# A change to a kernel

A Trainium2 kernel in raw Bass. Each change is traced through the code before it is run; then its result is given, and at the end why.

## The inputs

From the reference program:

~~~python
D_MODEL = 1024
BATCH = 1
SEQ = 256
DEPTH = 1
DEC_BATCH = 8
DEC_SEQ = 1
PAST_LEN = 256
PAGE_SIZE = 128
HEAD_DIM = 64
NSA_HEADS = 8
NSA_KV_HEADS = 2
NSA_GROUP = NSA_HEADS // NSA_KV_HEADS
CMP_BLOCK = 32
CMP_STRIDE = 16
CMP_HIDDEN = 256
SEL_BLOCK = 64
N_SEL = 8
WINDOW = 512
NSA_Q_BLOCK = 64
MOBA_HEADS = 8
MOBA_BLOCK = 256
MOBA_TOPK = 3
MOBA_Q_BLOCK = 32
N_EXPERTS = 32
TOP_K = 4
D_FF = D_MODEL
SWIGLU_LIMIT = 7.0
SWIGLU_ALPHA = 1.702
MOE_BLOCK = 128
ROPE_THETA = 10000.0
EPS = 1e-6
NEG = -1e30
POS_BIG = 1e30
kernel_name = 'nsa_moba_gated_hybrid_moe_step'
~~~

The reference program's inputs, by name, type and shape:

~~~text
x_prompt: float32 [1, 256, 1024]
x_sample: float32 [8, 1, 1024]
cache_nsa_cmp_k: float32 [20, 128, 2, 64]
cache_nsa_cmp_v: float32 [20, 128, 2, 64]
cache_nsa_sel_k: float32 [20, 128, 2, 64]
cache_nsa_sel_v: float32 [20, 128, 2, 64]
cache_nsa_win_k: float32 [8, 256, 2, 64]
cache_nsa_win_v: float32 [8, 256, 2, 64]
cache_moba_k: float32 [20, 128, 8, 64]
cache_moba_v: float32 [20, 128, 8, 64]
page_table: int32 [8, 2]
norm_attn: float32 [1024]
w_in: float32 [1024, 4888]
g_qa: float32 [64]
g_ka: float32 [3, 64]
g_kc: float32 [64]
cmp_pos_k: float32 [32, 64]
cmp_w1_k: float32 [2048, 256]
cmp_w2_k: float32 [256, 64]
cmp_pos_v: float32 [32, 64]
cmp_w1_v: float32 [2048, 256]
cmp_w2_v: float32 [256, 64]
g_qb: float32 [64]
g_kb: float32 [64]
w_up_a: float32 [512, 1024]
w_up_b: float32 [512, 1024]
w_out: float32 [1024, 1024]
norm_ffn: float32 [1024]
w_router: float32 [1024, 32]
b_router: float32 [32]
w_gu: float32 [32, 1024, 2048]
b_gu: float32 [32, 2048]
w_down: float32 [32, 1024, 1024]
b_down: float32 [32, 1024]
~~~

## The kernel

This version passes the check below. Parts that the changes do not touch are left out, as marked.

~~~python
from contextlib import ExitStack
import numpy as np
import concourse.bass as bass
from concourse import mybir
F32 = mybir.dt.float32
I32 = mybir.dt.int32
BF16 = mybir.dt.bfloat16
U32 = mybir.dt.uint32
ALU = mybir.AluOpType
ACT = mybir.ActivationFunctionType
X = mybir.AxisListType.X
P = 128
D = 1024
KC = D // P
SEQ = 256
DB = 8
TOK = SEQ + DB
NT = 3
ROWS = [P, P, DB]
PAGE = 128
N_PAGES = 2
HD = 64
HALF = HD // 2
NSA_H, NSA_G, GRP = 8, 2, 4
MOBA_H = 8
KVA = NSA_G * HD
NC = 15
CST_R = 16
HID = 256
NEXP, TOPK = 32, 4
CAP = 64
ROUNDS = -(-TOK // CAP)
TWICE = 2
PASSES = NEXP + 1
EPS = 1e-6
BIG = 1e30
LIMIT, ALPHA = 7.0, 1.702
# ... lines 38 to 45 stand in the diff
    parts = {}
    parts["ident"] = np.eye(P)
    pos = np.zeros((P, NT))
    pos[:, 0], pos[:, 1], pos[:, 2] = p, p + P, SEQ
    half = HD // 2
    inv = (np.float32(10000.0) ** (-np.arange(half, dtype=np.float32) / np.float32(half))).astype(np.float32)
    ang = pos.astype(np.float32)[:, :, None] * inv
    cos, sin = np.cos(ang.astype(np.float32)), np.sin(ang.astype(np.float32))
# ... lines 54 to 91 left out
    at, cols = {}, 0
    for name, a in parts.items():
        n = int(np.prod(a.shape[1:]))
        at[name] = (cols, a.shape[1:])
        cols += n
    packed = np.concatenate([np.asarray(a, np.float32).reshape(P, -1) for a in parts.values()], 1)
    return at, np.ascontiguousarray(packed, dtype=np.float32)
def build(nc, t, const_at, const_w):
    ctx = ExitStack()
    with ctx:
        total = 53200
        arena = ctx.enter_context(nc.sbuf_tensor("arena", [P, total], F32))
        banks = ctx.enter_context(nc.psum_tensor("banks", [P, 8, 512], F32))
        def sem(name):
            return ctx.enter_context(nc.semaphore(name))
        dve_chain, chained = sem("dve_chain"), [0]
        def settle(ins):
            ins.then_inc(dve_chain, 1)
            chained[0] += 1
            nc.vector.wait_ge(dve_chain, chained[0])
        taken = [0]
        def at(offset, *dims):
            n = int(np.prod(dims))
            assert offset + n <= total, (offset, n)
            v = arena[:, offset:offset + n]
            if len(dims) == 1:
                return v
            names = "abcd"[:len(dims)]
            return v.rearrange(f"p ({' '.join(names)}) -> p {' '.join(names)}",
                               **{k: d for k, d in zip(names[1:], dims[1:])})
# ... lines 122 to 130 left out
        cst = take(const_w)
        moe_at = taken[0]
        xnT = take(KC, TOK)
        blk_at = region(2 * 1536 + 1536)
        v_sel, v_win = take(NT, KVA), take(NT, KVA)
        v_moba = take(NT, 512)
        g_nsa = take(NT, 24)
        qaT, qbT, kbT = take(4, TOK), take(4, TOK), take(4, TOK)
        ksT, kwT = take(TOK), take(TOK)
        kcT = take(NC + 120)
        small = take(64)
        out_at = region(2 * 4 * TOK)
        k_at = region(19 * P * 2)
        d_at = region(2 * 9 * 256 + 2 * 540)
        assert taken[0] <= total, taken[0]
        def const(name):
            c, shape = const_at[name]
# ... lines 148 to 151 left out
        ident, cos, sin = const("ident"), const("cos"), const("sin")
# ... lines 153 to 156 left out
        def rows_item(src, chunks, width):
            view = src.rearrange("(c p) n -> p c n", p=P)
# ... lines 159 to 166 left out
        ring_in = [sem(f"ring_in{s}") for s in range(RING)]
        ring_count = [0] * RING
        landed = {}
        def load_item(eng, n):
            s = n % RING
            if items[n] == "up_a":
                for g in range(NSA_G):
                    dst = ring[64 * g:64 * g + 64, s, :].rearrange("p (c n) -> p c n", c=4)
                    eng.dma_start(dst, up_a[g]).then_inc(ring_in[s], 16)
                ring_count[s] += 32
            else:
                dst, src = items[n](s)
                eng.dma_start(dst, src).then_inc(ring_in[s], 16)
                ring_count[s] += 16
            landed[n] = ring_count[s]
        def slot(n, chunks):
            width = SLOT // chunks
            return ring[:, n % RING, 0:chunks * width].rearrange("p (c n) -> p c n", c=chunks)
        def promise():
            count = [0] * RING
            for n, item in enumerate(items):
                count[n % RING] += 32 if item == "up_a" else 16
# ... lines 189 to 195 stand in the diff
            if group not in stored:
# ... lines 197 to 227 stand in the diff
                    act.wait_ge(mean_done, 1)
                    nc.scalar.activation(rstd, rstd, ACT.Sqrt).then_inc(root_done, 1)
                    for c in range(1, KC, 2):
                        act.wait_ge(turned, c + 1)
# ... lines 232 to 440 stand in the diff
        c_final, c_kept, c_zero, small_in, prompt_in = sem("c_final"), sem("c_kept"), sem("c_zero"), sem("small_in"), sem("prompt_in")
        rT = [at(k_at + 2432 * i, 19, P) for i in range(2)]
        hidden = [at(d_at + 4608 + 540 * i, 2, NSA_G, 9 * NC) for i in range(2)]
        w2 = [at(blk_at + 128 * i, 2, HD) for i in range(2)]
        pos_rows = [at(blk_at + 256 + P * i, P) for i in range(2)]
        pre, cube, bend = ([at(blk_at + 512 + 1080 * a + 270 * i, 270) for i in range(4)] for a in range(3))
        kc_rows = at(blk_at + 3752, 2, P)
        kc_sq, kc_ss = at(blk_at + 4008, 2 * P), at(blk_at + 4264, 4)
        vcZ, vc_rows = at(k_at + 4096, 4, P), at(k_at + 4608, 2, P)
        pieces = [(0, NC, 0), (1, 120, 9 - 8)]
        GELU_C = float(np.sqrt(2.0 / np.pi))
# ... lines 452 to 473 stand in the diff
                    if job < 2:
                        mm = nc.tensor.transpose(banks[:, job % 4, 0:CST_R], pos_rows[job][0:CST_R, :], ident[0:CST_R, 0:CST_R])
# ... lines 476 to 482 stand in the diff
                    pe.wait_ge(ring_in[(6 + i) % RING], landed[6 + i])
                    for e in range(2):
                        pe.wait_ge(c_out[e], [6, 10][i])
                    for m in range(2):
                        for r in range(CST_R):
                            first = CST_R * (r % 8) + r // 8
# ... lines 489 to 508 left out
            def copies(eng, copy, e):
                for job in range(e, 20, 2):
                    eng.wait_ge(c_turned, job + 1)
                    if job < 2:
                        eng.wait_ge(c_zero, 1)
                        pairs = rT[job][:, 18, :].rearrange("p (r c) -> p c r", c=CST_R)
                        copy(pairs[:, 0:2, :], banks[:, job % 4, 0:CST_R].rearrange("p (c r) -> p c r", r=8)).then_inc(c_out[e], 1)
                    else:
                        i, q = divmod(job - 2, 9)
                        pairs = rT[i][:, 2 * q:2 * q + 2, :].rearrange("p a (r c) -> p a c r", c=CST_R)
                        copy(pairs, banks[:, job % 4, 0:2 * P].rearrange("p (a c r) -> p a c r", a=NSA_G, r=8)).then_inc(c_out[e], 1)
# ... lines 520 to 535 left out
            def _(dve):
                copies(dve, nc.vector.tensor_copy, 1)
                for k in range(4):
                    dve.wait_ge(hid_done, k + 1)
                    bank = banks[:, 4 + k, :]
# ... lines 541 to 544 left out
                for k in range(4):
                    dve.wait_ge(h_chain, k + 1)
                    view = lambda a, g: a.rearrange("p (s g c) -> p s g c", s=9, g=NSA_G)[:, :, g, :]
# ... lines 548 to 556 left out
                sq = kc_sq.rearrange("p (a d) -> p a d", d=HD)
# ... lines 558 to 563 left out
                nc.vector.tensor_tensor(x, x, head_gain[:, 6, :].unsqueeze(1).broadcast_to([P, 4, HD]), ALU.mult).then_inc(c_normed, 1)
# ... lines 565 to 577 left out
        slot_in = [sem(f"cache_slot{i}") for i in range(3)]
        q_spread, k_turned, k_out, qk_done = sem("q_spread"), sem("k_turned"), [sem("k_out_act"), sem("k_out_dve")], sem("qk_done")
        gate_e, gate_done, gate_rows, d_min, d_exp = (sem("d_" + x) for x in ("ge", "gd", "gr", "min", "exp"))
        d_prob, d_turned, d_kept, pv_done, o_out, o_turned, o_kept = (sem("d_" + x) for x in ("prob", "turned", "kept", "pv", "oout", "oturned", "okept"))
        K_NAMES = ("cache_nsa_sel_k", "cache_nsa_win_k", "cache_moba_k")
        V_NAMES = ("cache_nsa_sel_v", "cache_nsa_win_v", "cache_moba_v")
# ... lines 584 to 592 stand in the diff
                        if q - 3 < DB:
                            sp.wait_ge(k_turned, 3 * (q - 3) + 3)
                        else:
                            sp.wait_ge(pv_done, q - 3 - DB + 1)
                    dst, arrived = cache[q % 3], slot_in[q % 3]
                    for g in range(N_PAGES):
                        page = sp.value_load(pages[0:1, 2 * b + g:2 * b + g + 1], min_val=0, max_val=t["cache_moba_k"].shape[0] - 1)
                        sp.dma_start(dst[:, P * g:P * g + P], t[names[0]][page].rearrange("p h d -> p (h d)")).then_inc(arrived, 16)
                        sp.dma_start(dst[:, 512 + 512 * g:1024 + 512 * g], t[names[2]][page].rearrange("p h d -> p (h d)")).then_inc(arrived, 16)
# ... lines 602 to 604 left out
            def _(pool):
                nc.gpsimd.memset(at(d_at, 1728), 0.0).then_inc(q_spread, 1)
                nc.gpsimd.memset(at(d_at + 2368, 808), 0.0).then_inc(q_spread, 1)
            @block.tensor
            def _(pe):
                def turn_keys(b):
                    pe.wait_ge(slot_in[b % 3], 80 * (b // 3 + 1))
                    for k in range(3):
                        job = 3 * b + k
# ... lines 614 to 940 left out
        g_done, g_sig, up_done, up_scaled, merged, out_done, out_added, x_in = (sem("m_" + x) for x in ("g", "sig", "up", "scaled", "merged", "out", "added", "x"))
# ... lines 942 to 956 left out
        bias = at(m_at, 3 * D)
        bias_parts = at(m_at + 3 * D, 3 * D // 2).bitcast(BF16)
        SPLIT = 3 * NEXP
        with nc.Block() as block:
# ... lines 961 to 1030 left out
            def _(dve):
# ... lines 1032 to 1046 left out
                for j in range(4):
                    nc.vector.tensor_copy(at(k_at, D)[0:DB, 256 * j:256 * j + 256], banks[32 * j:32 * j + DB, 4, 0:256]).then_inc(out_added, 1)
                dve.wait_ge(out_added, 8)
                nc.vector.tensor_tensor(h[0:DB, 2, :], h[0:DB, 2, :], at(k_at, D)[0:DB, :], ALU.add).then_inc(out_added, 1)
        free = [(d_at + 3 * D, total), (m_at, m_at + 3 * D), (m_at + 3 * D + 3 * D // 2, out_at - 64), (blk_at + 3 * D, m_at), (out_at, k_at - 16)]
# ... lines 1052 to 1054 left out
            a, b = free[k]
            free[k] = (a + n, b)
            return at(a, *dims)
        def etake_bf16(rows, *dims):
            n = int(np.prod(dims))
            names = "abcd"[:len(dims)]
# ... lines 1061 to 1067 stand in the diff
        acc = etake(KC, TOK)
        TAIL = 64 + DB
        tail_rows = xn2[:, 2, :]
        w_router, b_router = etake(KC, NEXP), etake(NEXP)
        logits, top8, top_f, gate4 = etake(NT, NEXP), etake(NT, 8), etake(NT, 8), etake(NT, 8)
# ... lines 1073 to 1082 left out
        S = {n: sem("e_" + n) for n in names}
        r_in, r_done, r_exp, r_counted, r_max = (sem("r_" + x) for x in ("in", "done", "exp", "counted", "max"))
        r_cast, r_left, r_tail_left, r_copied = sem("r_cast"), sem("r_left"), sem("r_tail_left"), sem("r_copied")
# ... lines 1086 to 1101 left out
                        nc.tensor.matmul(banks[:, 1, NEXP * i:NEXP * i + NEXP], const("before") if k == i else ones, chosen[:, k, :], start=(k == 0), stop=(k == i))
# ... lines 1103 to 1177 left out
        BG, BU, BX, BT, BA, BY, BS = 0, 1, 2, 3, 4, 5, 6
# ... lines 1179 to 1383 left out
                nc.tensor.matmul(banks[:, 7, 0:1], const("before"), over[:, 1:2], start=True, stop=True).then_inc(l_found, 1)
                gate_up(pe, 0, 0, 0)
                pe.wait_ge(l_wanted, 2)
                nc.tensor.matmul(banks[:, 7, 1:2], const("before"), over[:, 3:4], start=True, stop=True)
# ... lines 1388 to 1602 left out
    for name, shape in _OUTPUTS:
# ... lines 1604 to 1607 left out
~~~

## The check

Each version is built for the chip and then run in the instruction-level simulator with its race detector on. The run must end, and the outputs must be finite and agree with the reference within bounds. A version can fail by a data race, a semaphore race, a deadlock, NaN or inf, wrong values, a read of memory that it has not written, or a refusal by the build. The simulator fills memory that was never written with NaN and refuses most reads of bytes that still belong to an earlier tile.

## Change 1, to the kernel above

~~~diff
--- before.py
+++ after.py
@@ -38,8 +38,8 @@
 QSCALE = -(HD ** -0.5)
 SLOT = 4096
 RING = 6
-BLOCK_AT = [0, 512, 1024, 1304, 1816, 2328]
-BLOCK_W = [512, 512, 280, 512, 512, 512]
+BLOCK_AT = [512, 1024, 0, 1304, 1816, 2328]
+BLOCK_W = [512, 280, 512, 512, 512, 512]
 GATES_AT = 2840
 def constants():
     p = np.arange(P)
@@ -189,7 +189,7 @@
                 landed[n] = count[n % RING]
             return count
         dense_count = promise()
-        const_in, rows_in, vec_in = sem("const_in"), sem("rows_in"), sem("vec_in")
+        const_in, vec_in = sem("const_in"), sem("vec_in")
         pages_in, ffn_gain_in = sem("pages_in"), sem("ffn_gain_in")
         stored, store_count = {}, {}
         def store(eng, dst, src, group):
@@ -197,31 +197,16 @@
                 stored[group], store_count[group] = sem(f"stored_{group}"), 0
             eng.dma_start(dst, src).then_inc(stored[group], 16)
             store_count[group] += 16
-        def norm_phase(tag, src, dst, gain, scratch, first):
-            sq_done, mean_done, root_done = sem(tag + "sq"), sem(tag + "mean"), sem(tag + "root")
-            scaled = sem(tag + "scaled")
-            turned, copied = sem(tag + "turned"), sem(tag + "copied")
+        def norm_phase(src, dst, gain, scratch):
+            sq_done, mean_done, root_done = sem("n2_sq"), sem("n2_mean"), sem("n2_root")
+            scaled, turned, copied = sem("n2_scaled"), sem("n2_turned"), sem("n2_copied")
             sumsq, rstd = small[:, 0:3], small[:, 4:7]
-            cleared = sem(tag + "cleared") if first else None
             with nc.Block() as block:
                 @block.sync
                 def _(sp):
-                    if not first:
-                        sp.dma_start(gain, t["norm_ffn"].partition_broadcast(P)).then_inc(ffn_gain_in, 16)
-                    if first:
-                        sp.wait_ge(cleared, 1)
-                        sp.dma_start(src[:, 0:2, :], t["x_prompt"].rearrange("a (t p) d -> p (a t) d", p=P)).then_inc(rows_in, 16)
-                        sp.dma_start(src[0:DB, 2, :], t["x_sample"].rearrange("a b d -> (a b) d")).then_inc(rows_in, 16)
-                        sp.dma_start(gain, t["norm_attn"].partition_broadcast(P)).then_inc(vec_in, 16)
-                        sp.dma_start(cst, t["const"]).then_inc(const_in, 16)
-                        for i, v in enumerate([t["g_qa"], t["g_ka"][0], t["g_ka"][1], t["g_ka"][2], t["g_qb"], t["g_kb"], t["g_kc"]]):
-                            sp.dma_start(head_gain[:, i, :], v.partition_broadcast(P)).then_inc(vec_in, 16)
-                        for n in range(RING):
-                            load_item(sp, n)
+                    sp.dma_start(gain, t["norm_ffn"].partition_broadcast(P)).then_inc(ffn_gain_in, 16)
                 @block.scalar
                 def _(act):
-                    if first:
-                        act.wait_ge(rows_in, 32)
                     for i in range(NT):
                         nc.scalar.activation(scratch, src[:, i, :], ACT.Square, accum_out=sumsq[:, i:i + 1]).then_inc(sq_done, 1)
                         act.wait_ge(sq_done, i + 1)
@@ -232,209 +217,326 @@
                         nc.scalar.copy(xnT[:, c, :], banks[:, c, 0:TOK]).then_inc(copied, 1)
                 @block.vector
                 def _(dve):
-                    if first:
-                        nc.vector.memset(src[:, 2, :], 0.0).then_inc(cleared, 1)
-                        dve.wait_ge(vec_in, 16 * 8)
-                    else:
-                        dve.wait_ge(ffn_gain_in, 16)
+                    dve.wait_ge(ffn_gain_in, 16)
                     dve.wait_ge(sq_done, NT)
                     nc.vector.tensor_scalar(rstd, sumsq, 1.0 / D, EPS, ALU.mult, ALU.add).then_inc(mean_done, 1)
                     dve.wait_ge(root_done, 1)
                     settle(nc.vector.reciprocal(rstd, rstd))
-                    if not first:
-                        settle(nc.vector.memset(dst[:, 2, :], 0.0))
+                    settle(nc.vector.memset(dst[:, 2, :], 0.0))
                     for i in range(NT):
-                        r = P if first else ROWS[i]
+                        r = ROWS[i]
                         nc.vector.scalar_tensor_tensor(dst[0:r, i, :], src[0:r, i, :], rstd[0:r, i:i + 1], gain[0:r, :], ALU.mult, ALU.mult).then_inc(scaled, 1)
-                    if first:
-                        for i in (0, 4):
-                            settle(nc.vector.tensor_scalar(head_gain[:, i, :], head_gain[:, i, :], QSCALE, None, ALU.mult))
                     for c in range(0, KC, 2):
                         dve.wait_ge(turned, c + 1)
                         nc.vector.tensor_copy(xnT[:, c, :], banks[:, c, 0:TOK]).then_inc(copied, 1)
                 @block.tensor
                 def _(pe):
-                    if first:
-                        pe.wait_ge(const_in, 16)
                     pe.wait_ge(scaled, NT)
                     for c in range(KC):
                         for i in range(NT):
                             r = ROWS[i]
                             mm = nc.tensor.transpose(banks[:, c, P * i:P * i + r], dst[0:r, i, P * c:P * c + P], ident[0:r, 0:r])
                         mm.then_inc(turned, 1)
-        head_gain = at(out_at, 7, HD)
-        x_at = k_at
-        norm_phase("n1_", at(x_at, NT, D), at(x_at, NT, D), at(d_at, D), at(d_at + D, D), True)
-        proj_done, proj_evac, sq_done, ss_done = sem("proj_done"), sem("proj_evac"), sem("p_sq"), sem("p_ss")
-        ms_done, root_done, rope_done, v_copied = sem("p_ms"), sem("p_root"), sem("p_rope"), sem("p_vcopied")
+        head_gain, gain = at(out_at, 7, HD), at(out_at + 448, D)
+        xdT = at(out_at + 1472, KC, 32)
+        x = at(k_at, NT, D)
+        square_out = at(d_at + 4608, D)
+        eps, sumsq, rstd = small[:, 8:9], small[:, 0:3], small[:, 4:7]
+        pages = small[:, 16:32].bitcast(I32)
+        x_in, gain_in, n_root, n_scaled, n_turned = [sem(f"n_x{i}") for i in range(NT)], sem("n_gain"), sem("n_root"), sem("n_scaled"), sem("n_turned")
+        n_sq, n_kept, n_clear, n_gains = sem("n_sq"), [sem(f"n_kept{i}") for i in range(NT)], sem("n_clear"), sem("n_gains")
+        proj_done, tile_out, dec_out, ss_done = sem("proj_done"), sem("p_tile_out"), sem("p_dec_out"), sem("p_ss")
+        root_done, rope_done, v_copied = sem("p_root"), sem("p_rope"), sem("p_vcopied")
         p_turned, p_copied = sem("p_turned"), sem("p_copied")
-        cache_in, rows_cleared = sem("cache_in"), sem("rows_cleared")
-        raw = [at(blk_at + 1536 * i, NT, 512) for i in range(2)]
-        squares, xcos, xsin = at(blk_at + 3072, 1536), at(k_at, 1536), at(k_at + 1536, 1536)
-        head_ss = at(k_at + 3072, 24)
-        segs = [(0, 0, 8, 0), (1, 0, 2, 1), (1, 256, 2, 2), (2, 0, 2, 3), (3, 0, 8, 4), (4, 0, 8, 5)]
-        turns = {
-            0: [(qaT[:, j, :], P * j) for j in range(4)],
-            1: [(ksT, 256)],
-            2: [(kwT, 0)],
-            3: [(qbT[:, j, :], P * j) for j in range(4)],
-            4: [(kbT[:, j, :], P * j) for j in range(4)],
-        }
-        turns_before = [0, 4, 5, 6, 10, 14]
-        stores = {1: [("k_c", 0, KVA), ("v_c", 128, KVA), ("k_s", 256, KVA), ("v_s", 384, KVA)],
-                  2: [("k_w", 0, KVA), ("v_w", 128, KVA)],
-                  4: [("k_b", 0, 512)], 5: [("v_b", 0, 512)]}
-        for n in stores:
+        cache_in = sem("cache_in")
+        ROW = 2 * 512 + P
+        raw = [at(blk_at + ROW * i, ROW) for i in range(4)]
+        squares, xcos, xsin = [at(k_at + ROW * i, ROW) for i in range(2)], at(k_at + 2 * ROW, ROW), at(k_at + 3 * ROW, ROW)
+        head_ss = [at(k_at + 4 * ROW + 18 * i, 18) for i in range(2)]
+        def tiles(row, w=512):
+            return row[:, 0:1024].rearrange("p (t c) -> p t c", t=2)[:, :, 0:w]
+        def decoded(row):
+            return row[:, 1024:ROW]
+        K_CMP, K_WIN, Q_A, Q_B, K_B, V_B = range(6)
+        segs = {K_CMP: [(0, 1, slice(0, 32)), (256, 2, slice(64, 96))], K_WIN: [(0, 3, slice(0, 32))]}
+        whole_gain = {Q_A: 0, Q_B: 4, K_B: 5}
+        dec_copies = {K_CMP: 1, K_WIN: 2, V_B: 4}
+        jobs_of = {K_CMP: 1, K_WIN: 1, Q_A: 3, Q_B: 3, K_B: 3}
+        jobs_before = [0, 1, 2, 5, 8]
+        turned_in = {2: [K_CMP, K_WIN], 3: [Q_A], 4: [Q_B], 5: [K_B]}
+        turned_to = {Q_A: qaT, Q_B: qbT, K_B: kbT}
+        stores = {K_CMP: [("k_c", 0, 0), ("v_c", 128, 1), ("k_s", 256, 2), ("v_s", 384, 3)], K_WIN: [("k_w", 0, 0), ("v_w", 128, 1)]}
+        for n in (K_CMP, K_WIN, K_B, V_B):
             stored[n], store_count[n] = sem(f"stored_{n}"), 0
-        cmp_rows = [at(d_at + 2304 * i, 9, NSA_G, 2 * HD).rearrange("p s g (two d) -> p s g two d", two=2) for i in range(2)]
+        cmp_rows = [at(d_at + 2304 * i, 9, 2, P) for i in range(2)]
+        def cmp_group(i, q, g):
+            return cmp_rows[i][:, q].rearrange("p two (g d) -> p g two d", g=NSA_G)[:, g]
         with nc.Block() as block:
             @block.sync
             def _(sp):
-                pages = at(k_at + 3100, 16).bitcast(I32)
+                for i in range(2):
+                    sp.dma_start(x[:, i, :], t["x_prompt"][0, P * i:P * i + P, :]).then_inc(x_in[i], 16)
+                    if i == 0:
+                        sp.dma_start(gain, t["norm_attn"].partition_broadcast(P)).then_inc(gain_in, 16)
+                        sp.dma_start(cst, t["const"]).then_inc(const_in, 16)
+                sp.dma_start(x[0:DB, 2, :], t["x_sample"].rearrange("a b d -> (a b) d")).then_inc(x_in[2], 16)
+                load_item(sp, 0)
+                for i, v in enumerate([t["g_qa"], t["g_ka"][0], t["g_ka"][1], t["g_ka"][2], t["g_qb"], t["g_kb"], t["g_kc"]]):
+                    sp.dma_start(head_gain[:, i, :], v.partition_broadcast(P)).then_inc(vec_in, 16)
                 sp.dma_start(pages[0:1, :], t["page_table"].rearrange("a b -> (a b)").unsqueeze(0)).then_inc(pages_in, 16)
+                for n in range(1, RING):
+                    load_item(sp, n)
                 sp.wait_ge(pages_in, 16)
-                for b in range(DB):
-                    for g in range(N_PAGES):
-                        page = sp.value_load(pages[0:1, 2 * b + g:2 * b + g + 1], min_val=0, max_val=t["cache_nsa_cmp_k"].shape[0] - 1)
-                        for kv, name in enumerate(("cache_nsa_cmp_k", "cache_nsa_cmp_v")):
-                            for group in range(NSA_G):
-                                sp.dma_start(cmp_rows[kv][64 * g:64 * g + 64, 1 + b, group],
-                                             t[name][page].rearrange("(p two) g d -> p g two d", two=2)[:, group]).then_inc(cache_in, 16)
+                def cached(batches):
+                    for b in batches:
+                        for g in range(N_PAGES):
+                            page = sp.value_load(pages[0:1, 2 * b + g:2 * b + g + 1], min_val=0, max_val=t["cache_nsa_cmp_k"].shape[0] - 1)
+                            for kv, name in enumerate(("cache_nsa_cmp_k", "cache_nsa_cmp_v")):
+                                sp.dma_start(cmp_rows[kv][64 * g:64 * g + 64, 1 + b].rearrange("p two c -> p (two c)"),
+                                             t[name][page].rearrange("(p two) g d -> p (two g d)", two=2)).then_inc(cache_in, 16)
+                def keep_kv(n):
+                    sp.wait_ge(rope_done, n + 1)
+                    for name, c, j in stores[n]:
+                        p_out, s_out = t["p_" + name], t["s_" + name]
+                        store(sp, p_out.rearrange("a (t p) h d -> p (a t) (h d)", p=P), tiles(raw[n])[:, :, c:c + KVA], n)
+                        dst = s_out.rearrange("a b h d -> (a b) (h d)") if n == K_CMP else s_out[:, SEQ, :, :].rearrange("a h d -> a (h d)")
+                        store(sp, dst, decoded(raw[n])[32 * j:32 * j + DB, :], n)
                 for n in range(6):
                     sp.wait_ge(proj_done, 3 * (n + 1))
                     load_item(sp, n + RING)
-                    if n in stores:
-                        sp.wait_ge(rope_done, n + 1) if n < 5 else sp.wait_ge(proj_evac, 36)
-                        for name, c, w in stores[n]:
-                            p_out, s_out = t["p_" + name], t["s_" + name]
-                            store(sp, p_out.rearrange("a (t p) h d -> p (a t) (h d)", p=P), raw[n % 2][:, 0:2, c:c + w], n)
-                            dst = s_out.rearrange("a b h d -> (a b) (h d)") if name not in ("k_w", "v_w") else None
-                            if name in ("k_w", "v_w"):
-                                dst = s_out[:, SEQ, :, :].rearrange("a h d -> a (h d)")
-                            store(sp, dst, raw[n % 2][0:DB, 2, c:c + w], n)
+                    if n == 1:
+                        keep_kv(K_CMP)
+                        cached(range(0, 4))
+                    if n == 2:
+                        keep_kv(K_WIN)
+                        cached(range(4, DB))
+                sp.wait_ge(rope_done, 5)
+                store(sp, t["p_k_b"].rearrange("a (t p) h d -> p (a t) (h d)", p=P), tiles(raw[0]), K_B)
+                for j in range(4):
+                    store(sp, t["s_k_b"].rearrange("a b h d -> (a b) (h d)")[:, P * j:P * j + P], decoded(raw[0])[32 * j:32 * j + DB, :], K_B)
+                sp.wait_ge(tile_out, 4 * 5 + 2)
+                sp.wait_ge(dec_out, 2 * 5 + 7)
+                store(sp, t["p_v_b"].rearrange("a (t p) h d -> p (a t) (h d)", p=P), v_moba[:, 0:2, :], V_B)
+                store(sp, t["s_v_b"].rearrange("a b h d -> (a b) (h d)"), v_moba[0:DB, 2, :], V_B)
                 for name, src in (("s_k_w", "cache_nsa_win_k"), ("s_v_w", "cache_nsa_win_v")):
                     store(sp, t[name][:, 0:SEQ].rearrange("b s h d -> b (s h d)"), t[src].rearrange("b s h d -> b (s h d)"), "windows")
             @block.tensor
             def _(pe):
+                pe.wait_ge(const_in, 16)
+                for i in range(NT):
+                    r = ROWS[i]
+                    pe.wait_ge(n_scaled, i + 1)
+                    for c in range(KC):
+                        out = banks[:, 2 * i + c // 4, P * (c % 4):P * (c % 4) + P] if i < 2 else banks[:, 6, DB * c:DB * c + DB]
+                        mm = nc.tensor.transpose(out, x[0:r, i, P * c:P * c + P], ident[0:r, 0:r])
+                        if c % 4 == 3:
+                            mm.then_inc(n_turned, 1)
                 def project(n):
                     w = BLOCK_W[n]
                     weights = ring[:, n % RING, 0:KC * w].rearrange("p (c n) -> p c n", c=KC)
-                    pe.wait_ge(ring_in[n % RING], landed[n])
+                    def columns(c):
+                        return weights[:, c, :].rearrange("p (g j d) -> p j g d", g=NSA_G, j=GRP) if n == Q_A else weights[:, c, :]
+                    for i in range(2):
+                        if n == 0:
+                            pe.wait_ge(n_kept[i], 2)
+                        if i == 0:
+                            pe.wait_ge(ring_in[n % RING], landed[n])
+                        if n >= 2:
+                            pe.wait_ge(tile_out, 4 * (n - 2) + 2 * i + 2)
+                        out = banks[:, 2 * (n % 2) + i, 0:w]
+                        if n == Q_A:
+                            out = out.rearrange("p (j g d) -> p j g d", g=NSA_G, j=GRP)
+                        for c in range(KC):
+                            mm = nc.tensor.matmul(out, xnT[:, c, P * i:P * i + P], columns(c), start=(c == 0), stop=(c == KC - 1))
+                        mm.then_inc(proj_done, 1)
+                    if n == 0:
+                        pe.wait_ge(n_kept[2], 2)
                     if n >= 2:
-                        pe.wait_ge(proj_evac, 6 * (n - 1))
-                    for i in range(2):
-                        for c in range(KC):
-                            mm = nc.tensor.matmul(banks[:, 2 * (n % 2) + i, 0:w], xnT[:, c, P * i:P * i + P], weights[:, c, :],
-                                                  start=(c == 0), stop=(c == KC - 1))
-                        mm.then_inc(proj_done, 1)
-                    q = w // 4
+                        pe.wait_ge(dec_out, 2 * (n - 1) + [0, 0, 1, 3, 3, 3][n])
                     for c in range(KC):
                         for j in range(4):
-                            mm = nc.tensor.matmul(banks[32 * j:32 * j + DB, 4 + n % 2, 0:q], xnT[:, c, SEQ:TOK],
-                                                  weights[:, c, q * j:q * j + q], start=(c == 0), stop=(c == KC - 1),
-                                                  tile_position=(0, 32 * j))
+                            q = min(w - P * j, P)
+                            if q <= 0:
+                                continue
+                            out, part = banks[32 * j:32 * j + 32, 4 + n % 2, 0:q], weights[:, c, P * j:P * j + q]
+                            if n == Q_A:
+                                out, part = out.rearrange("p (g d) -> p g d", g=NSA_G), columns(c)[:, j]
+                            mm = nc.tensor.matmul(out, xdT[:, c, :], part, start=(c == 0), stop=(c == KC - 1), tile_position=(0, 32 * j))
                     mm.then_inc(proj_done, 1)
                 def turn(n):
                     pe.wait_ge(rope_done, n + 1)
-                    for k, (_, c0) in enumerate(turns[n]):
-                        job = turns_before[n] + k
+                    row = raw[n % 4]
+                    for k in range(jobs_of[n]):
+                        job = jobs_before[n] + k
                         if job >= 2:
                             pe.wait_ge(p_copied, job - 1)
-                        for i in range(NT):
-                            r = ROWS[i]
-                            mm = nc.tensor.transpose(banks[:, 6 + job % 2, P * i:P * i + r], raw[n % 2][0:r, i, c0:c0 + P], ident[0:r, 0:r])
+                        bank = banks[:, 6 + job % 2, :]
+                        if n in (K_CMP, K_WIN):
+                            c0 = 256 if n == K_CMP else 0
+                            for i in range(2):
+                                nc.tensor.transpose(bank[:, P * i:P * i + P], tiles(row)[:, i, c0:c0 + P], ident)
+                            mm = nc.tensor.transpose(bank[:, 256:384], decoded(row), ident)
+                        elif k < 2:
+                            for j in range(2):
+                                for i in range(2):
+                                    c0 = P * (2 * k + j)
+                                    mm = nc.tensor.transpose(bank[:, 256 * j + P * i:256 * j + P * i + P], tiles(row)[:, i, c0:c0 + P], ident)
+                        else:
+                            mm = nc.tensor.transpose(bank[:, 0:P], decoded(row), ident)
                         mm.then_inc(p_turned, 1)
                 for n in range(6):
                     project(n)
-                    if n >= 1:
-                        turn(n - 1)
+                    for m in turned_in.get(n, []):
+                        turn(m)
             @block.scalar
             def _(act):
+                for i in range(NT):
+                    r = ROWS[i]
+                    act.wait_ge(x_in[i], 16)
+                    nc.scalar.activation(square_out[0:r, :], x[0:r, i, :], ACT.Square, accum_out=sumsq[0:r, i:i + 1]).then_inc(n_sq, 1)
+                    act.wait_ge(n_sq, i + 1)
+                    if i == 0:
+                        act.wait_ge(n_clear, 1)
+                    nc.scalar.activation(rstd[0:r, i:i + 1], sumsq[0:r, i:i + 1], ACT.Sqrt, scale=1.0 / D, bias=eps[0:r, :]).then_inc(n_root, 1)
+                for i in range(2):
+                    act.wait_ge(n_turned, 2 * i + 1)
+                    nc.scalar.copy(xnT[:, 0:4, P * i:P * i + P], banks[:, 2 * i, :].rearrange("p (c n) -> p c n", c=4)).then_inc(n_kept[i], 1)
                 def evacuate(n):
                     w = BLOCK_W[n]
-                    q = w // 4
-                    if n >= 2:
-                        act.wait_ge(p_turned, turns_before[n - 1])
-                        act.wait_ge(v_copied, [0, 0, 0, 1, 3, 3][n])
-                        if n - 2 in stores:
-                            act.wait_ge(stored[n - 2], 32 * len(stores[n - 2]))
+                    if n == K_B:
+                        act.wait_ge(p_turned, 1)
+                        act.wait_ge(v_copied, 1)
+                        act.wait_ge(stored[K_CMP], 32 * len(stores[K_CMP]))
+                    if n < V_B and n >= 2:
+                        act.wait_ge(ss_done, n - 1)
                     for i in range(2):
                         act.wait_ge(proj_done, 3 * n + i + 1)
-                        nc.scalar.copy(raw[n % 2][:, i, 0:w], banks[:, 2 * (n % 2) + i, 0:w]).then_inc(proj_evac, 1)
+                        src = banks[:, 2 * (n % 2) + i, 0:w]
+                        if n == V_B:
+                            nc.scalar.copy(v_moba[:, i, :], src).then_inc(tile_out, 1)
+                            continue
+                        nc.scalar.copy(tiles(raw[n % 4], w)[:, i, :], src).then_inc(tile_out, 1)
+                        nc.scalar.activation(tiles(squares[n % 2], w)[:, i, :], src, ACT.Square).then_inc(tile_out, 1)
                     act.wait_ge(proj_done, 3 * n + 3)
-                    for j in range(4):
-                        nc.scalar.copy(raw[n % 2][0:DB, 2, q * j:q * j + q], banks[32 * j:32 * j + DB, 4 + n % 2, 0:q]).then_inc(proj_evac, 1)
-                def roots(s):
-                    nh = segs[s][2]
-                    act.wait_ge(ms_done, s + 1)
-                    nc.scalar.activation(head_ss[:, 0:NT * nh], head_ss[:, 0:NT * nh], ACT.Sqrt).then_inc(root_done, 1)
+                    bank = banks[:, 4 + n % 2, :]
+                    if n < V_B:
+                        rows = 96 if n == K_WIN else P
+                        nc.scalar.copy(decoded(raw[n % 4])[0:rows, :], bank[0:rows, 0:P]).then_inc(dec_out, 1)
+                        nc.scalar.activation(decoded(squares[n % 2])[0:rows, :], bank[0:rows, 0:P], ACT.Square).then_inc(dec_out, 1)
+                    if n == K_CMP:
+                        nc.scalar.copy(v_sel[0:DB, 2, :], bank[96:96 + DB, 0:P]).then_inc(dec_out, 1)
+                    if n == K_WIN:
+                        nc.scalar.copy(v_win[0:DB, 2, :], bank[32:32 + DB, 0:P]).then_inc(dec_out, 1)
+                        nc.scalar.copy(g_nsa[0:DB, 2, :], bank[64:64 + DB, 0:24]).then_inc(dec_out, 1)
+                    if n == V_B:
+                        for j in range(4):
+                            nc.scalar.copy(v_moba[0:DB, 2, P * j:P * j + P], bank[32 * j:32 * j + DB, 0:P]).then_inc(dec_out, 1)
+                def roots(n):
+                    act.wait_ge(ss_done, n + 1)
+                    nc.scalar.activation(head_ss[n % 2], head_ss[n % 2], ACT.Sqrt, scale=1.0 / HD, bias=eps).then_inc(root_done, 1)
                 def copies(n):
-                    for k, (dst, _) in enumerate(turns[n]):
-                        job = turns_before[n] + k
+                    for k in range(jobs_of[n]):
+                        job = jobs_before[n] + k
                         act.wait_ge(p_turned, job + 1)
-                        nc.scalar.copy(dst, banks[:, 6 + job % 2, 0:TOK]).then_inc(p_copied, 1)
-                act.wait_ge(rows_cleared, 2)
-                evacuate(0)
-                roots(0)
-                evacuate(1)
-                for n in range(1, 6):
-                    for s, seg in enumerate(segs):
-                        if seg[0] == n:
-                            roots(s)
-                    copies(n - 1)
-                    if n + 1 < 6:
-                        evacuate(n + 1)
+                        bank = banks[:, 6 + job % 2, :]
+                        if n in (K_CMP, K_WIN):
+                            dst, j = (ksT, 2) if n == K_CMP else (kwT, 0)
+                            nc.scalar.copy(dst[:, 0:SEQ], bank[:, 0:SEQ])
+                            nc.scalar.copy(dst[:, SEQ:TOK], bank[:, 256 + 32 * j:256 + 32 * j + DB]).then_inc(p_copied, 1)
+                        elif k < 2:
+                            nc.scalar.copy(turned_to[n][:, 2 * k:2 * k + 2, 0:SEQ], bank.rearrange("p (j c) -> p j c", j=2)).then_inc(p_copied, 1)
+                        else:
+                            nc.scalar.copy(turned_to[n][:, :, SEQ:TOK], bank[:, 0:P].rearrange("p (j b) -> p j b", j=4)[:, :, 0:DB]).then_inc(p_copied, 1)
+                for n in range(6):
+                    evacuate(n)
+                    for m in turned_in.get(n, []):
+                        copies(m)
+                    if n < V_B:
+                        roots(n)
             @block.gpsimd
             def _(pool):
-                for n in range(6):
-                    pool.wait_ge(proj_evac, 6 * (n + 1))
-                    for s, (blk, c0, nh, _) in enumerate(segs):
-                        if blk != n:
-                            continue
-                        if s >= 1:
-                            pool.wait_ge(ss_done, s)
-                        x = raw[n % 2][:, :, c0:c0 + nh * HD]
-                        nc.gpsimd.tensor_tensor(squares[:, 0:NT * nh * HD].rearrange("p (t c) -> p t c", t=NT), x, x, ALU.mult).then_inc(sq_done, 1)
-                    if n == 1:
-                        nc.gpsimd.tensor_copy(v_sel, raw[1][:, :, 384:512]).then_inc(v_copied, 1)
-                    if n == 2:
-                        nc.gpsimd.tensor_copy(v_win, raw[0][:, :, 128:256]).then_inc(v_copied, 1)
-                        nc.gpsimd.tensor_copy(g_nsa, raw[0][:, :, 256:280]).then_inc(v_copied, 1)
-                    if n == 5:
-                        nc.gpsimd.tensor_copy(v_moba, raw[1]).then_inc(v_copied, 1)
+                nc.gpsimd.memset(eps, EPS).then_inc(n_clear, 1)
+                nc.gpsimd.memset(xdT, 0.0).then_inc(n_clear, 1)
+                nc.gpsimd.memset(g_nsa, 0.0).then_inc(n_clear, 1)
+                nc.gpsimd.memset(decoded(raw[K_WIN])[96:P, :], 0.0).then_inc(n_clear, 1)
+                pool.wait_ge(n_clear, 4)
+                pool.wait_ge(tile_out, 4)
+                nc.gpsimd.tensor_copy(v_sel[:, 0:2, :], tiles(raw[K_CMP])[:, :, 384:512]).then_inc(v_copied, 1)
+                pool.wait_ge(tile_out, 8)
+                nc.gpsimd.tensor_copy(v_win[:, 0:2, :], tiles(raw[K_WIN])[:, :, 128:256]).then_inc(v_copied, 1)
+                nc.gpsimd.tensor_copy(g_nsa[:, 0:2, :], tiles(raw[K_WIN])[:, :, 256:280]).then_inc(v_copied, 1)
             @block.vector
             def _(dve):
-                for i in range(2):
-                    nc.vector.memset(raw[i][:, 2, :], 0.0).then_inc(rows_cleared, 1)
-                for s, (n, c0, nh, gi) in enumerate(segs):
-                    x = raw[n % 2][:, :, c0:c0 + nh * HD].rearrange("p t (h d) -> p t h d", d=HD)
-                    full = [P, NT, nh, HD]
-                    view = lambda a: a[:, 0:NT * nh * HD].rearrange("p (t h d) -> p t h d", t=NT, h=nh)
-                    ss = head_ss[:, 0:NT * nh].rearrange("p (t h) -> p t h", t=NT)
-                    dve.wait_ge(sq_done, s + 1)
-                    nc.vector.tensor_reduce(ss, view(squares), X, ALU.add).then_inc(ss_done, 1)
-                    dve.wait_ge(ss_done, s + 1)
-                    nc.vector.tensor_scalar(ss, ss, 1.0 / HD, EPS, ALU.mult, ALU.add).then_inc(ms_done, 1)
-                    dve.wait_ge(root_done, s + 1)
+                for i in range(NT):
+                    r = ROWS[i]
+                    dve.wait_ge(n_root, i + 1)
+                    settle(nc.vector.reciprocal(rstd[0:r, i:i + 1], rstd[0:r, i:i + 1]))
+                    if i == 0:
+                        dve.wait_ge(gain_in, 16)
+                    nc.vector.scalar_tensor_tensor(x[0:r, i, :], x[0:r, i, :], rstd[0:r, i:i + 1], gain[0:r, :], ALU.mult, ALU.mult).then_inc(n_scaled, 1)
+                    if i >= 1:
+                        dve.wait_ge(n_turned, 2 * i)
+                        nc.vector.tensor_copy(xnT[:, 4:8, P * (i - 1):P * i], banks[:, 2 * i - 1, :].rearrange("p (c n) -> p c n", c=4)).then_inc(n_kept[i - 1], 1)
+                dve.wait_ge(n_turned, 6)
+                dve.wait_ge(n_clear, 4)
+                for dst in (xdT[:, :, 0:DB], xnT[:, :, SEQ:TOK]):
+                    nc.vector.tensor_copy(dst, banks[:, 6, 0:KC * DB].rearrange("p (c b) -> p c b", c=KC)).then_inc(n_kept[2], 1)
+                dve.wait_ge(vec_in, 16 * 7)
+                for i in (0, 4):
+                    settle(nc.vector.tensor_scalar(head_gain[:, i, :], head_gain[:, i, :], QSCALE, None, ALU.mult))
+                def turned_by(x, angle, shape, xc, xs, rows):
+                    lo = shape[:-1] + [HALF]
+                    c, s = (a[rows] for a in angle)
+                    nc.vector.tensor_tensor(xc, x, c.broadcast_to(shape), ALU.mult)
+                    nc.vector.tensor_tensor(xs[..., 0:HALF], x[..., HALF:HD], s[..., 0:HALF].broadcast_to(lo), ALU.mult)
+                    return nc.vector.tensor_tensor(xs[..., HALF:HD], x[..., 0:HALF], s[..., HALF:HD].broadcast_to(lo), ALU.mult)
+                by_tile = [a[:, 0:2, :].unsqueeze(2) for a in (cos, sin)]
+                by_head = [a[:, 2, :].unsqueeze(1) for a in (cos, sin)]
+                for n in range(5):
+                    row, ss = raw[n % 4], head_ss[n % 2]
+                    dve.wait_ge(tile_out, 4 * n + 4)
+                    dve.wait_ge(dec_out, 2 * n + 2 + [0, 1, 3, 3, 3][n])
+                    if n == K_WIN:
+                        for i in range(2):
+                            nc.vector.tensor_reduce(ss[:, 8 * i:8 * i + 4], tiles(squares[1])[:, i, 0:256].rearrange("p (h d) -> p h d", d=HD), X, ALU.add)
+                        nc.vector.tensor_reduce(ss[:, 16:18], decoded(squares[1]).rearrange("p (h d) -> p h d", d=HD), X, ALU.add).then_inc(ss_done, 1)
+                    else:
+                        nc.vector.tensor_reduce(ss, squares[n % 2].rearrange("p (h d) -> p h d", d=HD), X, ALU.add).then_inc(ss_done, 1)
+                    dve.wait_ge(root_done, n + 1)
                     settle(nc.vector.reciprocal(ss, ss))
-                    settle(nc.vector.tensor_tensor(x, x, ss.unsqueeze(3).broadcast_to(full), ALU.mult))
-                    settle(nc.vector.tensor_tensor(x, x, head_gain[:, gi, :].unsqueeze(1).unsqueeze(1).broadcast_to(full), ALU.mult))
-                    nc.vector.tensor_tensor(view(xcos), x, cos.unsqueeze(2).broadcast_to(full), ALU.mult)
-                    lo = [P, NT, nh, HALF]
-                    nc.vector.tensor_tensor(view(xsin)[:, :, :, 0:HALF], x[:, :, :, HALF:HD], sin[:, :, 0:HALF].unsqueeze(2).broadcast_to(lo), ALU.mult)
-                    settle(nc.vector.tensor_tensor(view(xsin)[:, :, :, HALF:HD], x[:, :, :, 0:HALF], sin[:, :, HALF:HD].unsqueeze(2).broadcast_to(lo), ALU.mult))
-                    if s == 0:
-                        pairs = x.rearrange("p t (j g) d -> p t j g d", g=NSA_G)
-                        for g in range(NSA_G):
-                            last = nc.vector.tensor_tensor(pairs[:, :, :, g, :], view(xcos)[:, :, GRP * g:GRP * g + GRP, :],
-                                                           view(xsin)[:, :, GRP * g:GRP * g + GRP, :], ALU.add)
+                    if n in segs:
+                        for c0, g, rows in segs[n]:
+                            h = c0 // HD
+                            wide, thin = [P, 2, 2, HD], [32, 2, HD]
+                            a = tiles(row)[:, :, c0:c0 + P].rearrange("p t (h d) -> p t h d", d=HD)
+                            b = decoded(row)[rows].rearrange("p (h d) -> p h d", d=HD)
+                            ra = ss[:, 0:16].rearrange("p (t h) -> p t h", t=2)[:, :, h:h + 2].unsqueeze(3).broadcast_to(wide)
+                            rb = ss[rows, 16:18].unsqueeze(2).broadcast_to(thin)
+                            nc.vector.tensor_tensor(a, a, ra, ALU.mult)
+                            settle(nc.vector.tensor_tensor(b, b, rb, ALU.mult))
+                            gg = head_gain[:, g, :].unsqueeze(1)
+                            nc.vector.tensor_tensor(a, a, gg.unsqueeze(1).broadcast_to(wide), ALU.mult)
+                            settle(nc.vector.tensor_tensor(b, b, gg[rows].broadcast_to(thin), ALU.mult))
+                            ca, sa = (v[:, 0:256].rearrange("p (t h d) -> p t h d", t=2, d=HD) for v in (xcos, xsin))
+                            cb, sb = (v[rows, 256:384].rearrange("p (h d) -> p h d", d=HD) for v in (xcos, xsin))
+                            turned_by(a, by_tile, wide, ca, sa, slice(0, P))
+                            settle(turned_by(b, by_head, thin, cb, sb, rows))
+                            nc.vector.tensor_tensor(a, ca, sa, ALU.add)
+                            last = nc.vector.tensor_tensor(b, cb, sb, ALU.add)
+                            if c0 != segs[n][-1][0]:
+                                settle(last)
                     else:
-                        last = nc.vector.tensor_tensor(x, view(xcos), view(xsin), ALU.add)
-                    if s == len(segs) - 1 or segs[s + 1][0] != n:
-                        last.then_inc(rope_done, 1)
-                        dve.wait_ge(rope_done, n + 1)
-                    else:
-                        settle(last)
+                        full, wide, thin = [P, 18, HD], [P, 2, 8, HD], [P, 2, HD]
+                        heads = lambda v: v.rearrange("p (h d) -> p h d", d=HD)
+                        split = lambda v: (v[:, 0:1024].rearrange("p (t h d) -> p t h d", t=2, d=HD), v[:, 1024:ROW].rearrange("p (h d) -> p h d", d=HD))
+                        settle(nc.vector.tensor_tensor(heads(row), heads(row), ss.unsqueeze(2).broadcast_to(full), ALU.mult))
+                        settle(nc.vector.tensor_tensor(heads(row), heads(row), head_gain[:, whole_gain[n], :].unsqueeze(1).broadcast_to(full), ALU.mult))
+                        (a, b), (ca, cb), (sa, sb) = split(row), split(xcos), split(xsin)
+                        turned_by(a, by_tile, wide, ca, sa, slice(0, P))
+                        settle(turned_by(b, by_head, thin, cb, sb, slice(0, P)))
+                        last = nc.vector.tensor_tensor(row, xcos, xsin, ALU.add)
+                    last.then_inc(rope_done, 1)
+                    dve.wait_ge(rope_done, n + 1)
         c_turned, c_out = sem("c_turned"), [sem("c_copied_act"), sem("c_copied_dve")]
         hid_done, h_chain, bent, h_ready = sem("hid_done"), sem("h_chain"), sem("bent"), sem("h_ready")
         packed_done, rows_out, c_ms, c_root, c_normed = sem("packed_done"), sem("rows_out"), sem("c_ms"), sem("c_root"), sem("c_normed")
@@ -452,22 +554,21 @@
         with nc.Block() as block:
             @block.sync
             def _(sp):
-                for n in stores:
-                    sp.wait_ge(stored[n], 32 * len(stores[n]))
+                for n in (K_CMP, K_WIN, K_B, V_B):
+                    sp.wait_ge(stored[n], store_count[n])
                 for i, kv in enumerate("kv"):
                     sp.dma_start(pos_rows[i][0:CST_R, :], t["cmp_pos_" + kv].rearrange("(p two) d -> p (two d)", two=2)).then_inc(small_in, 16)
                     sp.dma_start(w2[i], t["cmp_w2_" + kv].rearrange("(m p) d -> p m d", p=P)).then_inc(small_in, 16)
                 for i, name in enumerate(("p_k_c", "p_v_c")):
-                    for g in range(NSA_G):
-                        sp.dma_start(cmp_rows[i][:, 0, g], t[name].rearrange("a (p two) g d -> (a p) g two d", two=2)[:, g]).then_inc(prompt_in, 16)
+                    sp.dma_start(cmp_rows[i][:, 0].rearrange("p two c -> p (two c)"), t[name].rearrange("a (p two) g d -> (a p) (two g d)", two=2)).then_inc(prompt_in, 16)
                 for i in range(2):
                     sp.wait_ge(hid_done, 2 * (i + 1))
                     load_item(sp, 6 + i + RING)
             @block.tensor
             def _(pe):
                 pe.wait_ge(small_in, 64)
-                pe.wait_ge(prompt_in, 64)
-                pe.wait_ge(cache_in, 16 * 64)
+                pe.wait_ge(prompt_in, 32)
+                pe.wait_ge(cache_in, 16 * 32)
                 for job in range(20):
                     if job >= 4:
                         pe.wait_ge(c_out[job % 2], job // 2 - 1)
@@ -476,7 +577,7 @@
                     else:
                         i, q = divmod(job - 2, 9)
                         for g in range(NSA_G):
-                            mm = nc.tensor.transpose(banks[:, job % 4, P * g:P * g + P], cmp_rows[i][:, q, g].rearrange("p two d -> p (two d)"), ident)
+                            mm = nc.tensor.transpose(banks[:, job % 4, P * g:P * g + P], cmp_group(i, q, g), ident)
                     mm.then_inc(c_turned, 1)
                 for i in range(2):
                     w1 = slot(6 + i, 16)
@@ -584,9 +685,7 @@
         with nc.Block() as block:
             @block.sync
             def _(sp):
-                pages = at(k_at + 3100, 16).bitcast(I32)
-                sp.dma_start(pages[0:1, :], t["page_table"].rearrange("a b -> (a b)").unsqueeze(0)).then_inc(pages_in, 16)
-                sp.wait_ge(pages_in, 32)
+                sp.wait_ge(pages_in, 16)
                 for q in range(2 * DB):
                     b, names = q % DB, (K_NAMES if q < DB else V_NAMES)
                     if q >= 3:
@@ -1061,7 +1160,7 @@
             return etake(-(-n // 2)).bitcast(BF16)[0:rows, 0:n].rearrange(
                 f"p ({' '.join(names)}) -> p {' '.join(names)}", **{k: d for k, d in zip(names[1:], dims[1:])})
         xn2 = at(d_at, NT, D)
-        norm_phase("n2_", h, xn2, at(k_at, D), at(k_at + D, D), False)
+        norm_phase(h, xn2, at(k_at, D), at(k_at + D, D))
         free.append((k_at, d_at))
         x_parts = etake_bf16(P, 2, 3, D)
         tail_parts = etake_bf16(P, D)
~~~

### Trace

1. The hunks in order.
   - Blocks are reordered to K_CMP 512, K_WIN 280, Q_A, Q_B, K_B, V_B; `rows_in` goes.
   - `norm_phase` keeps only its second use.
   - The first norm joins the projection block: x at `k_at`, transposes in banks 0-3 and 6, `xdT` padded to 32 columns, rows `raw` of 1152 words (4), `squares` (2), `head_ss` 18 words (2).
   - `cmp_rows` changes layout and `cache_in` becomes 16*32.
   - The compression block's waits on `stored`, `prompt_in` and its transposes follow the new layout.
   - The page reload goes; the second norm's call is shortened.

2. Space. `raw`: 4*1152 = 4608, equal to `region(2 * 1536 + 1536)`. At `k_at`, 4*1152+36 = 4644 of 4864. `cmp_rows`: 2*2304 = 4608, then `square_out` to 5632 of 5688. At `out_at`, 448+1024+256 = 1728 of 2112. Everything fits.

3. Norm order. Does a square overwrite x before its transpose? `squares[0]` covers words 0..1151 of x, so tile 0 and the first 128 words of tile 1. Words 0..1023 lie in tile 0; they are written after `proj_done`, which needs `n_kept[0]` >= 2, hence tile 0's transposes. The decode part 1024..1151 is written after `proj_done` 3, behind `pe.wait_ge(n_kept[2], 2)`. `squares[1]` comes later still. For banks, project(0) writes bank 0 after `n_kept[0]` 2 and bank 1 after `n_kept[1]` 2; bank 1's reader belongs to `n_kept[0]`. Closed.

4. Slot reuse and counts. `dec_out` increments are 3 for n=0, 4 for n=1, then 2 each. PE at n=2 waits 2*1+1 = 3; n=3 waits 4+3 = 7; n=4 waits 9. Vector at n=1 waits 4+1 = 5, covering the two decode evacuations. `tile_out` at n=2, i=0 waits 2, i=1 waits 4: bank 0 then bank 1 released. K_B reuses `raw[0]` after `p_turned` 1, `v_copied` 1 and `stored` 32*4 = 128, which is 8 DMAs of 16. The counts agree.

5. Deadlock. ScalarE runs evacuate(0), roots(0), evacuate(1), roots(1), evacuate(2), then copies. PE's turn(K_CMP) and turn(K_WIN) follow project(2) and need `rope_done` 1 and 2, which need roots(0) and roots(1), already issued. Later, copies(Q_A) needs `rope_done` 3, fed by roots(2), which precedes evacuate(3). Job 2 needs `p_copied` 1. No cycle appears. SP's `cached` needs only pages and `rope_done`.

6. K_WIN decode matmuls. With w = 280, `q = min(w - P * j, P)` gives 128, 128, 24, and -104 (skipped). Rows 0..31 and 32..63 of bank 5 get columns 0..127; rows 64..95 get only columns 0..23; rows 96..127 get nothing. The evacuation sets `rows = 96 if n == K_WIN` and runs `nc.scalar.copy(decoded(raw[n % 4])[0:rows, :], bank[0:rows, 0:P])`. It reads rows 64..95, columns 24..127.
   Has anything written those words? The x transposes use `2 * i + c // 4` = 0..3 and bank 6; project(0) decode uses bank 4; turns use 6 and 7, and later. Bank 5's first writer in the printed block is this very project(1), and the projection is the first printed compute phase. The Trainium skill's PSUM page says `first_mm` clears bits and not data, so the unaddressed columns gain no data from the start flag. The copy therefore reads never-written PSUM. The Square activation next reads the same words.

7. Does the pool memset cover it? `nc.gpsimd.memset(decoded(raw[K_WIN])[96:P, :], 0.0)` clears only SBUF rows 96..127 of `raw[1]`. It helps the later transpose, not the bank read, and rows 64..95 are overwritten by the copy. The bad words then enter `nc.tensor.transpose(bank[:, 256:384], decoded(row), ident)`.

8. K_WIN squares. The reduction takes `decoded(squares[1])` over all 128 partitions. Square wrote rows 0..95. Rows 96..127 sit at `k_at` words 2176..2303, which is x tile 2, columns 128..255. That tile is now loaded by `sp.dma_start(x[0:DB, 2, :], ...)` in rows 0..7 only, and the former `memset(src[:, 2, :], 0.0)` was removed. So rows 96..127 are also unwritten: a second read of that kind.

9. K_WIN head sums. `ss[:, 8 * i:8 * i + 4]` and `ss[:, 16:18]` are written; columns 4..7 and 12..15 of `head_ss[1]` are not. n=1 is that buffer's first use, at `k_at`+4626, beyond x's 3072 words. `roots(1)` takes the Sqrt of all 18 and `reciprocal(ss, ss)` reads them too. That makes a third. The rope uses only heads 0 and 1 of each tile, so these columns reach no output, yet they are read.

10. K_CMP for contrast: w = 512 fills all four quadrants, because `xdT` gives 32 rows per quadrant, zeros included; `squares[0]` and `head_ss[0]` are filled whole. Nothing unwritten is touched there, so n=1 is the first trouble.

11. Remaining hunks. `cmp_rows` totals 8*2*2 = 32 cache DMAs and 2 prompt DMAs; the waits 16*32 and 32 agree. `pages` in `small[:, 16:32]` is clear of eps at 8, and the only `pages_in` increment is now 16. Q_A's column permutation follows the same (j, g) order in tile and decode parts. `v_sel[:, 0:2]` is read from `raw[0]` columns 384..511, untouched by the rope at 0..127 and 256..383.

12. Weighing. The read of bank 5, rows 64..95, columns 24..127 is certain on every schedule and comes first, at evacuate(1); steps 8 and 9 follow it. The initialisation could only lie in unprinted lines, and the allocator lines shown suggest none. The NaN fill may instead surface as NaN on the way, a near alternative label. The forecast is a failure by reading memory never written.

Verdict before the run: it reads memory that it has not written, or goes out of bounds (chance of passing: 20 in 100).

### Result

The version was refused by the build.

~~~text
AssertionError: matmul: the stationary operand (lhsT) lowers to [[53200, 128], [128, 2], [1, 64]], which must be a [K, M] pattern with exactly one free dimension (got 3 dims including the partition dim); slice or rearrange lhsT so its free dims merge (the compiler back end: "RHS AP can only have one free dimension")
  line 1704, in kernel: build(nc, t, const_at, packed.shape[1])
  line 567, in build: @block.tensor
  line 580, in _: mm = nc.tensor.transpose(banks[:, job % 4, P * g:P * g + P], cmp_group(i, q, g), ident)
~~~

## Trying a fix

The message refuses `cmp_group(i, q, g)` as lhsT: `[[53200, 128], [128, 2], [1, 64]]`. The new `cmp_rows` keeps `(two, g, d)` within a row of 256 words, so one group's two halves of 64 words lie 128 apart and cannot merge. The old layout put them side by side. The slip is the new `cmp_group` and its transpose. A repair needs single-dimension operands while partitions still mean `(two d)`. Four 64-column products with `ident`, at output partitions 0 and 64, supply this and keep the 32 merged cache DMAs. No other printed stationary operand has this shape. The refusal also hides the unwritten reads of steps 6, 8 and 9, which hold in the code: K_WIN evacuates, reduces and roots more than was written. These are mended too.

~~~diff
--- before.py
+++ after.py
@@ -270,6 +270,6 @@
             stored[n], store_count[n] = sem(f"stored_{n}"), 0
         cmp_rows = [at(d_at + 2304 * i, 9, 2, P) for i in range(2)]
-        def cmp_group(i, q, g):
-            return cmp_rows[i][:, q].rearrange("p two (g d) -> p g two d", g=NSA_G)[:, g]
+        def cmp_half(i, q, g, two):
+            return cmp_rows[i][:, q, two, HD * g:HD * g + HD]
         with nc.Block() as block:
             @block.sync
@@ -421,5 +421,5 @@
                     bank = banks[:, 4 + n % 2, :]
                     if n < V_B:
-                        rows = 96 if n == K_WIN else P
+                        rows = 64 if n == K_WIN else P
                         nc.scalar.copy(decoded(raw[n % 4])[0:rows, :], bank[0:rows, 0:P]).then_inc(dec_out, 1)
                         nc.scalar.activation(decoded(squares[n % 2])[0:rows, :], bank[0:rows, 0:P], ACT.Square).then_inc(dec_out, 1)
@@ -459,5 +459,5 @@
                 nc.gpsimd.memset(xdT, 0.0).then_inc(n_clear, 1)
                 nc.gpsimd.memset(g_nsa, 0.0).then_inc(n_clear, 1)
-                nc.gpsimd.memset(decoded(raw[K_WIN])[96:P, :], 0.0).then_inc(n_clear, 1)
+                nc.gpsimd.memset(decoded(raw[K_WIN])[64:P, :], 0.0).then_inc(n_clear, 1)
                 pool.wait_ge(n_clear, 4)
                 pool.wait_ge(tile_out, 4)
@@ -499,6 +499,8 @@
                     if n == K_WIN:
                         for i in range(2):
+                            if i == 0:
+                                settle(nc.vector.memset(ss, 0.0))
                             nc.vector.tensor_reduce(ss[:, 8 * i:8 * i + 4], tiles(squares[1])[:, i, 0:256].rearrange("p (h d) -> p h d", d=HD), X, ALU.add)
-                        nc.vector.tensor_reduce(ss[:, 16:18], decoded(squares[1]).rearrange("p (h d) -> p h d", d=HD), X, ALU.add).then_inc(ss_done, 1)
+                        nc.vector.tensor_reduce(ss[0:64, 16:18], decoded(squares[1])[0:64, :].rearrange("p (h d) -> p h d", d=HD), X, ALU.add).then_inc(ss_done, 1)
                     else:
                         nc.vector.tensor_reduce(ss, squares[n % 2].rearrange("p (h d) -> p h d", d=HD), X, ALU.add).then_inc(ss_done, 1)
@@ -578,5 +580,7 @@
                         i, q = divmod(job - 2, 9)
                         for g in range(NSA_G):
-                            mm = nc.tensor.transpose(banks[:, job % 4, P * g:P * g + P], cmp_group(i, q, g), ident)
+                            for two in range(2):
+                                mm = nc.tensor.matmul(banks[HD * two:HD * two + HD, job % 4, P * g:P * g + P], cmp_half(i, q, g, two), ident,
+                                                      start=True, stop=True, tile_position=(0, HD * two))
                     mm.then_inc(c_turned, 1)
                 for i in range(2):
~~~

Each stationary operand is now 128 by 64 with one free dimension, and the bank keeps its `(two d)` rows for each group. `c_turned` still rises once a job. The K_WIN edits leave counts and space unchanged; rows 64 to 127 of `raw[1]` are zero and `head_ss[1]` is cleared before its partial sums. The main risks are a 64-column tile at position 64 being treated differently and a fault in left-out code that reads other rows. A pass is more likely than not. Chance of passing: 66 in 100.

The patched version failed with a data race.

~~~text
RaceCondition: Serialization hazard (Pool instruction with Q7 core 4 writing SBUF partitions 64-79 then Pool instruction with Q7 core 0 writing SBUF partitions 64-79): the earlier instruction is Pool instruction #7 and engine Pool is only synchronized with Pool instructions through #4 when the current instruction issues; two Q7 cores both reading, or both writing, the same 16 SBUF partitions at the same time can corrupt data and hang the Pool engine (seen on trn2 hardware). Make the Pool engine wait for the earlier instruction's completion before it issues the current one.
Earlier instruction:
I-848 :  PL Memset out=[dt.float32@arena_set+36060:[[53200, 128], [1, 72]]] mode=Const constant=0  update:S[n_clear]++1
Current instruction:
I-849 :  PL Memset out=[dt.float32@arena_set+3436124:[[53200, 64], [1, 128]]] mode=Const constant=0  update:S[n_clear]++1
~~~

### A second try, on top of the first

The refusal of the stationary operand is gone, and a data race that it hid now shows; the first patch fell short of it. A Pool operand counts its Q7 cores from its start partition. The memset of `g_nsa`, which is I-848 over 128 partitions and 72 words, puts core 4 on partitions 64 to 79. The next memset, I-849 on `decoded(raw[K_WIN])[64:P, :]`, starts at 64 and so puts core 0 there. Nothing waits between them. The diff's start at 96 had the same slip, with cores 6 and 0 on 96 to 111. A repair can make Pool wait for the three full-height memsets first. `n_clear` counts them, so `pool.wait_ge(n_clear, 3)` before the last one supplies it. The following wait for 4 already separates it from the copies.

~~~diff
--- before.py
+++ after.py
@@ -459,4 +459,5 @@
                 nc.gpsimd.memset(xdT, 0.0).then_inc(n_clear, 1)
                 nc.gpsimd.memset(g_nsa, 0.0).then_inc(n_clear, 1)
+                pool.wait_ge(n_clear, 3)
                 nc.gpsimd.memset(decoded(raw[K_WIN])[64:P, :], 0.0).then_inc(n_clear, 1)
                 pool.wait_ge(n_clear, 4)
~~~

The three earlier memsets come before the wait on the same engine and need nothing from it, so it cannot block, and the total of `n_clear` stays 4. The shifted memset then runs alone, since the wait for 4 guards its other side. The reported hazard is closed. What remains open is whatever the simulation had not reached yet: the 64-column tiles, the K_WIN sums, and rows that left-out lines may read. That keeps the forecast moderate. Chance of passing: 66 in 100.

The patched version passed the check.

The run confirms that both reported faults are gone; the patched version was not run on a chip. The patch cures them and keeps the 32 cache DMAs. It gives up two transposes per job for four identity products, and Pool's last memset no longer overlaps the others. Splitting or moving the `g_nsa` memset alone would not have been enough, since the memset of `xdT` also covers all 128 partitions and comes before the shifted one with no wait. No run tested the K_WIN edits alone. "rows 64 to 127 of `raw[1]` are zero" holds only for its 128 decode words.

## Why change 1 failed

In a plain matmul or transpose such as these, a stationary operand must lower to exactly one free dimension, after the free dims that can merge have merged. The rule comes from the message, which quotes the compiler back end. Before change 1, `two` and `d` were adjacent in a group's row and merged in `"p two d -> p (two d)"`.

The second rule concerns Pool. Q7 cores are counted from an operand's start partition, and program order does not hold one core back until another has finished. Two cores must therefore not both read, or both write, the same 16 partitions without a wait or an explicit drain between the instructions.

On a chip. The build refuses this version, so no program exists and nothing reaches a chip.

The trace in hindsight. Step 11 went wrong. It closed the new layout on DMA counts: "8*2*2 = 32 cache DMAs and 2 prompt DMAs; the waits 16*32 and 32 agree". Those counts are right, but the strides of `cmp_group(i, q, g)` were never written out. They were visible before the run, although the refusing rule itself is taken here from the message.

Step 7 asked of the Pool memset only which rows it covers. It did not count the cores from partition 96, so it missed the overlap with the `g_nsa` memset just before it.

Step 12 ranked the unwritten read of bank 5 as met first; a refusal while building precedes every simulator event. The unordered Pool memsets also come before evacuate(1), because the decode matmuls need `n_kept[2]`, which needs `n_clear` 4. So step 10's "n=1 is the first trouble" is wrong too. Step 5's "SP's `cached` needs only pages and `rope_done`" is not exact: SP also waits for `proj_done` 6 and 9 first. Its finding of no cycle stands. The reads named in steps 6, 8 and 9 follow from the printed lines, but no run reached them unmended: the first try removed them together with the refused operand. The arithmetic in steps 2 to 4 recounts correctly but for one slip: step 4's "then 2 each" does not hold for V_B, whose evacuation adds 4 to `dec_out` (3 + 4 + 3·2 + 4 = 17, the `2 * 5 + 7` that SP waits for). No wait that step 4 checks depends on it.

To carry over. When a change moves a reordering out of the DMAs into a view passed as the stationary operand of a TensorE matmul or transpose, write out that view's step and count pairs and check that its free dimensions merge into one. When it adds a Pool instruction whose operands start at another partition than those of earlier Pool instructions, count the Q7 cores from each start, against every earlier Pool instruction that no wait or explicit drain has covered.
